# A change to a kernel

A Trainium2 kernel in Tile for eight cores. Each change is traced through the code before it is run; then its result is given, and at the end why.

## The inputs

From the reference program:

~~~python
D_MODEL = 1024
BATCH = 1
SEQ = 256
DEPTH = 2
HEAD_DIM = 128
MOBA_HEADS = 4
RET_HEADS = 4
MOBA_BLOCK = 256
MOBA_TOPK = 3
MOBA_QCHUNK = 32
RET_CHUNK = 128
CONV_WIDTH = 3
PEER_HEADS = 8
PEER_NKEYS = 128
PEER_NEXPERTS = PEER_NKEYS * PEER_NKEYS
PEER_TOPK = 16
PEER_DKEY = 256
PEER_TOKCHUNK = 128
ROPE_THETA = 10000.0
EPS = 1e-6
N_EVEN = (DEPTH + 1) // 2
N_ODD = DEPTH // 2
MOBA_W = MOBA_HEADS * HEAD_DIM
RET_W = RET_HEADS * HEAD_DIM
EVEN_SPLITS = (MOBA_W, MOBA_W, MOBA_W, RET_W, RET_W, RET_W, RET_W)
EVEN_IN = sum(EVEN_SPLITS)
EVEN_OUT_IN = MOBA_W + RET_W
kernel_name = "moba_retention_shortconv_peer_hybrid"
_drawn_inputs = setup_float32
def setup_float32(seed: int = 0) -> dict:
    key = jax.random.key(0)
    ks = jax.random.split(key, 16)
    f32 = jnp.float32
    nrm = lambda k, shape, sc: jax.random.normal(k, shape, f32) * sc
    return {
        "x": nrm(ks[0], (BATCH, SEQ, D_MODEL), 1.0),
        "norm_mix": 1.0 + nrm(ks[1], (DEPTH, D_MODEL), 0.02),
        "norm_ffn": 1.0 + nrm(ks[2], (DEPTH, D_MODEL), 0.02),
        "even_w_in": nrm(ks[3], (N_EVEN, D_MODEL, EVEN_IN), D_MODEL ** -0.5),
        "even_w_out": nrm(ks[4], (N_EVEN, EVEN_OUT_IN, D_MODEL), EVEN_OUT_IN ** -0.5),
        "odd_w_in": nrm(ks[5], (N_ODD, D_MODEL, 3 * D_MODEL), D_MODEL ** -0.5),
        "odd_conv": nrm(ks[6], (N_ODD, CONV_WIDTH, D_MODEL), CONV_WIDTH ** -0.5),
        "odd_w_out": nrm(ks[7], (N_ODD, D_MODEL, D_MODEL), D_MODEL ** -0.5),
        "peer_w_q": nrm(ks[8], (DEPTH, D_MODEL, PEER_HEADS * PEER_DKEY), D_MODEL ** -0.5),
        "peer_sub_keys": nrm(ks[9], (DEPTH, PEER_HEADS, 2, PEER_NKEYS, PEER_DKEY // 2), (PEER_DKEY // 2) ** -0.5),
        "peer_u": nrm(ks[10], (DEPTH, PEER_NEXPERTS, D_MODEL), D_MODEL ** -0.5),
        "peer_v": nrm(ks[11], (DEPTH, PEER_NEXPERTS, D_MODEL), 0.1),
        "final_norm": 1.0 + nrm(ks[12], (D_MODEL,), 0.02),
    }
def setup_float32(seed=0):
    import zlib
    import numpy as np
    out = dict(_drawn_inputs(seed))
    spreads = {}
    factors = {'norm_ffn': 5.115, 'final_norm': 2.886}
    for name, (base, spread) in spreads.items():
        noise = np.random.default_rng([zlib.crc32(name.encode()), seed]).standard_normal(out[name].shape)
        drawn = base * np.exp(spread * noise) if base else spread * noise
        out[name] = __import__('jax').numpy.asarray(drawn.astype(out[name].dtype))
    for name, factor in factors.items():
        out[name] = (out[name] * factor).astype(out[name].dtype)
    return out
def setup_inputs():
    return {k: jnp.asarray(v).astype(jnp.bfloat16) for k, v in setup_float32(0).items()}
~~~

## The kernel

This version passes the check below. Lines that stand in the diff are not repeated here, as marked.

~~~python
import ml_dtypes
import numpy as np
import concourse.bass as bass
from concourse import mybir
F32 = mybir.dt.float32
BF = mybir.dt.bfloat16
U32 = mybir.dt.uint32
AF = mybir.ActivationFunctionType
OP = mybir.AluOpType
AX = mybir.AxisListType
RG = [list(range(8))]
CORES = ("core_a", "core_b", "hbm")
EPS = 1e-6
SCALE = 128 ** -0.5
def input_shard_spec():
    return {
        "even_w_out": (None, CORES, None),
        "odd_w_out": (None, CORES, None),
        "odd_conv": (None, None, CORES),
        "peer_u": (None, CORES, None),
        "peer_v": (None, CORES, None),
    }
def _tables():
    p = np.arange(128)
    t = np.arange(256)
# ... lines 26 to 32 stand in the diff
    dec = np.zeros((8, 128, 2, 256))
    flags = np.zeros((8, 128, 2))
    for c in range(8):
        if c < 4:
            flags[c, :, 0] = 1.0
        else:
            flags[c, :, 1] = 1.0
            g = 1.0 - 2.0 ** (-5.0 - (c - 4))
            dec[c] = np.where(m <= n, g ** np.maximum(n - m, 0) * SCALE, 0.0)
    percore = np.concatenate([dec.reshape(8, 128, 512), flags], 2)
    sel = (p[:, None, None] % 16 + 16 * np.arange(2)[None, :, None] == np.arange(32)[None, None, :])
# ... lines 44 to 50 stand in the diff
        [f(np.eye(128)), f(sel), f(np.tile(t[None, :128], (128, 1))), f(blk), f(tsel), f(hm), f(cmask)], 1
    )
    return cf, cb.astype(ml_dtypes.bfloat16), percore.astype(np.float32)
def kernel(tc, ins, outs):
    nc = tc.nc
    out = outs[0]
    V, A, P, T = nc.vector, nc.scalar, nc.gpsimd, nc.tensor
    cf_np, cb_np, pc_np = _tables()
    cf_d = nc.inline_tensor(cf_np, name="cf")
    cb_d = nc.inline_tensor(cb_np, name="cb")
    pc_d = nc.inline_tensor(pc_np, name="pcc")
    pid = nc.partition_id()
    base = pid * 128 + (pid // 4) * 1024
    gbase = (pid % 4) * 128 + 3072
    with (
        tc.sbuf_pool(name="c", bufs=1) as cp,
        tc.sbuf_pool(name="tab", bufs=1) as tb,
        tc.sbuf_pool(name="w", bufs=1) as wp,
        tc.psum_pool(name="ps", bufs=2) as ps,
    ):
        def bank(tag, dt=F32):
            return ps.tile([128, 512 if dt == F32 else 1024], dt, name=tag, tag=tag)
# ... lines 73 to 84 stand in the diff
            return w0[:, bass.ds(off, n)].rearrange("(k p) c -> p k c", p=128)
        for s, o in ((0, 0), (1, 512), (2, 1024)):
            ld(out=win[:, :, s, :], in_=wcols(base + o, 128))
# ... lines 88 to 110 stand in the diff
        dec = pcs[:, 0:512].rearrange("p (a m) -> p a m", a=2)
        fm = pcs[:, 512:513]
        fr = pcs[:, 513:514]
        ones = cp.tile([128, 128], F32, name="ones")
# ... lines 115 to 123 stand in the diff
        vt = [[None] * 4, [None] * 4]
# ... lines 125 to 148 stand in the diff
            if ev[0] % 2:
                V.tensor_copy(out=o, in_=i)
            else:
                A.copy(out=o, in_=i)
        def prep_keys(l):
            keysT[l] = tb.tile([128, 128, 16], BF, name="kT", tag="kT", bufs=1)
            for g in range(2):
                b_ = bank("tp", BF)
# ... lines 157 to 184 stand in the diff
        rs0 = sb("rs0", [2])
        for a in range(2):
            b_ = bank("tp", BF)
            for k in range(8):
                T.transpose(b_[:, 128 * k : 128 * k + 128], x_sb[:, a, 128 * k : 128 * k + 128], idb)
            V.tensor_tensor(
                out=xT0[:, :, 128 * a : 128 * a + 128], in0=b_[:].rearrange("p (k t) -> p k t", k=8),
# ... lines 192 to 199 stand in the diff
            V.tensor_scalar(out=diag[:, a, :], in0=idb, scalar1=rs0[:, a : a + 1], scalar2=None, op0=OP.mult)
            T.matmul(rrow[:, 128 * a : 128 * a + 128], ones[:], diag[:, a, :], start=True, stop=True)
        csr = sb("csr", [2, 256], tag="O1", bufs=2)
        V.tensor_tensor(out=csr[:], in0=rrow[:, 0:256].unsqueeze(1).to_broadcast([128, 2, 256]), in1=cf[:, 0:512].rearrange("p (c t) -> p c t", c=2), op=OP.mult)
        qk = []
        for s in range(2):
# ... lines 206 to 219 stand in the diff
        vg = bank("g")
        vg3 = vg[:].rearrange("p (a c) -> p a c", a=2)
        v_sb = sb("v_sb", [2, 128], BF)
        gr = sb("gr", [2, 128], tag="O2", bufs=2)
        for a in range(2):
            for k in range(8):
# ... lines 226 to 273 stand in the diff
                out=oT[:, :, 4 * a : 4 * a + 4, :].rearrange("p t s a -> p s t a"),
                in_=tpb[:, 0:128].rearrange("p (s t a) -> p s t a", s=4, t=2),
            )
        def exchange(dst, src, **kw):
            with tc.collective(replica_groups=RG, shared_outs=[dst], sems=1) as cc:
                (recv,) = cc.sems
                inc = cc.remote_dma_broadcast_einops(dst, src, remote_sem=recv, **kw)
                cc.wait_inc(recv, inc, acquire=[dst])
        def scatter_half(bb):
            part = sb("part", [1024], BF, bufs=2)
            V.tensor_copy(out=part[:, 0:512], in_=bb[0][:])
            A.copy(out=part[:, 512:1024], in_=bb[1][:])
            rec = sb("rec", [1024], BF, bufs=2)
            exchange(rec[:], part[:], rearrange="R (S a) x -> S (R a) x")
            return rec
        def project_out(zT, w_):
            recs = []
            for t in range(2):
                bb = [bank("r" if t == 0 else "g") for _ in range(2)]
                for d in range(2):
                    T.matmul(bb[d][:], zT[:, t].rearrange("p s a -> p (s a)"), w_[:, 512 * d : 512 * d + 512], start=True, stop=True)
                recs.append(scatter_half(bb))
            return recs
        def add_T(recs, h_old):
            h = sb("hT", [8, 32], bufs=2)
            b_ = bank("tp")
            b3 = b_[:, 0:256].rearrange("p (k t) -> p k t", k=8)
            for t in range(2):
                for k in range(8):
                    T.matmul(b3[:, k, 16 * t : 16 * t + 16], recs[t][:, 128 * k : 128 * k + 128], sel[:, 0, 0:16], start=True, stop=True)
            V.tensor_tensor(out=h[:], in0=b3, in1=h_old, op=OP.add)
            return h
        def norm_T(h, j, lo):
            sq = sb("sq", [8, 32], tag="hsq")
            A.activation(out=sq[:], in_=h[:], func=AF.Square)
            b2 = bank("tp")
            for k in range(8):
                T.matmul(b2[:, 0:32], onem[:], sq[:, k, :], start=k == 0, stop=k == 7)
            hg = sb("hg", [8, 32], tag="c")
            V.tensor_tensor(out=hg[:], in0=h[:], in1=gsf[:, j, :].unsqueeze(2).to_broadcast([128, 8, 32]), op=OP.mult)
            rw = sb("rw", [32])
            rsq(rw[:], b2[:, 0:32])
            xh = sb("xh", [8, 32], BF)
            V.tensor_tensor(out=xh[:], in0=hg[:], in1=rw[:].unsqueeze(1).to_broadcast([128, 8, 32]), op=OP.mult)
            xa = sb("xa", [8, 256], BF, tag="xT")
            exchange(xa[:], xh[:].rearrange("p k t -> p (k t)"), repeat="R p f -> S p R f")
            xhl = None
            if lo:
                xhl = sb("xhl", [8, 2, 32], BF)
                V.tensor_tensor(out=hg[:], in0=hg[:], in1=rw[:].unsqueeze(1).to_broadcast([128, 8, 32]), op=OP.mult)
                A.copy(out=xhl[:, :, 0, :], in_=xh[:])
                V.tensor_tensor(out=xhl[:, :, 1, :], in0=hg[:], in1=xh[:], op=OP.subtract)
            return xhl, xa[:].rearrange("p r (k t a) -> p k t r a", k=8, t=2)
        def peer(l, xhl, xa):
# ... lines 328 to 365 stand in the diff
            lay = bank("g")
            for r in range(2):
                V.tensor_tensor(
                    out=LI[:, r].rearrange("p v (h a) -> p v h a", h=4),
                    in0=ixf[:, r].unsqueeze(2).to_broadcast([128, 2, 4, 16]),
                    in1=blk.unsqueeze(1).to_broadcast([128, 2, 4, 16]), op=OP.mult,
                )
                for p_ in range(2):
                    T.matmul(lay[64 * r : 64 * r + 64, 32 * p_ : 32 * p_ + 32], LI[:, r, p_, :], tsel, start=True, stop=True)
            las = sb("las", [2, 32], BF)
            A.copy(out=las[:].rearrange("p a b -> p (a b)"), in_=lay[:, 0:64])
            c_ = sb("c_", [2, 16, 16], tag="part2")
            for r in range(2):
                P.tensor_tensor(
                    out=c_[:, r], in0=et[:, r, 0, :].unsqueeze(2).to_broadcast([128, 16, 16]),
                    in1=et[:, r, 1, :].unsqueeze(1).to_broadcast([128, 16, 16]), op=OP.mult,
                )
            cd = sb("cd", [2, 54])
            o = 0
            for a0, na, nb in ((0, 1, 16), (1, 1, 8), (2, 2, 5), (4, 4, 3), (8, 8, 1)):
                V.tensor_tensor(
                    out=cd[:, :, o : o + na * nb].rearrange("p r (a b) -> p r a b", a=na),
                    in0=et[:, :, 0, a0 : a0 + na].unsqueeze(3).to_broadcast([128, 2, na, nb]),
                    in1=et[:, :, 1, 0:nb].unsqueeze(2).to_broadcast([128, 2, na, nb]), op=OP.mult,
                )
                o += na * nb
            tt = sb("tt", [2, 16])
            for r in range(2):
                V.max(out=tt[:, r, 0:8], in_=cd[:, r, :])
                V.match_replace(out=cd[:, r, :], in_to_replace=tt[:, r, 0:8], in_values=cd[:, r, :], imm_value=-1.0)
                V.max(out=tt[:, r, 8:16], in_=cd[:, r, :])
            z = sb("z", [2])
            V.tensor_reduce(out=z[:], in_=tt[:], axis=AX.X, op=OP.add)
            V.reciprocal(out=z[:], in_=z[:])
            tz = sb("tz", [2, 32], BF)
# ... lines 401 to 406 stand in the diff
                V.tensor_tensor(
                    out=L[:, r].rearrange("p a (h b) -> p a h b", h=4),
                    in0=cm[:, r].unsqueeze(2).to_broadcast([128, 16, 4, 16]),
                    in1=blk.unsqueeze(1).to_broadcast([128, 16, 4, 16]), op=OP.mult,
                )
                for a in range(16):
                    T.matmul(ctb[64 * r : 64 * r + 64, 32 * a : 32 * a + 32], L[:, r, a, :], tz[:, r, :], start=True, stop=True)
            ct = sb("ct", [32, 16], BF)
            A.copy(out=ct[:], in_=ctb[:].rearrange("p (a t) -> p t a", a=16))
            gts = []
            for half in range(2):
# ... lines 418 to 464 stand in the diff
                        T.matmul(bb[d][:], hid[i // 4][:, i % 4, t].rearrange("p r a -> p (r a)"), vt[l][i // 4][:, i % 4, 512 * d : 512 * d + 512], start=i == 0, stop=i == 15)
                recs.append(scatter_half(bb))
            return recs
        recs = project_out(oT, wo[0])
        win1 = cp.tile([128, 8, 3, 128], BF, name="win1", tag="win")
# ... lines 470 to 478 stand in the diff
        for k in range(8):
# ... lines 480 to 497 stand in the diff
        for s in (1, 2, 0):
            o = b1[:, 256 * s : 256 * s + 256] if s < 2 else b2[:, 0:256]
            for k in range(8):
                T.matmul(o, win1[:, k, s, :], xn1[:, k], start=k == 0, stop=k == 7)
        cg = sb("cg", [256], tag="W", bufs=3)
        A.copy(out=cg[:], in_=b1[:, 256:512])
        uu = sb("uu", [258], tag="W", bufs=3)
        V.memset(uu[:, 0:2], 0.0)
        V.tensor_tensor(out=uu[:, 2:258], in0=b2[:, 0:256], in1=cg[:], op=OP.mult)
        y = sb("y", [256], tag="W", bufs=3)
        V.tensor_scalar(out=y[:], in0=uu[:, 0:256], scalar1=cwf[:, 0:1], scalar2=None, op0=OP.mult)
        V.scalar_tensor_tensor(out=y[:], in0=uu[:, 1:257], scalar=cwf[:, 1:2], in1=y[:], op0=OP.mult, op1=OP.add)
        V.scalar_tensor_tensor(out=y[:], in0=uu[:, 2:258], scalar=cwf[:, 2:3], in1=y[:], op0=OP.mult, op1=OP.add)
        zT = sb("zT", [2, 8, 16], BF, tag="oT")
        for t in range(2):
            V.tensor_tensor(
                out=zT[:, t], in0=b1[:, 0:256].rearrange("p (s t a) -> p t s a", s=8, t=2)[:, t],
# ... lines 515 to 522 stand in the diff
            T.matmul(hnb[32 * (k // 2) : 32 * (k // 2) + 32, 128 * (k % 2) : 128 * (k % 2) + 128], h[:, k, :], idf[:], start=True, stop=True)
        hn = sb("hn", [256], tag="W", bufs=3)
        V.tensor_copy(out=hn[:], in_=hnb[:, 0:256])
        b_ = bank("tp")
        for q in range(4):
            for t in range(2):
                T.matmul(b_[32 * q : 32 * q + 32, 0:256], sel[:, t, :], recs[t][:, 256 * q : 256 * q + 256], start=t == 0, stop=t == 1)
        V.tensor_tensor(out=hn[:], in0=b_[:, 0:256], in1=hn[:], op=OP.add)
        s_ = sb("hs", [1])
        A.activation(out=junk[:, 0:256], in_=hn[:], func=AF.Square, accum_out=s_[:])
        b2 = bank("tp")
        T.matmul(b2[:, 0:1], onesb, s_[:], start=True, stop=True)
        rsq(s_[:], b2[:, 0:1])
        fin = sb("fin", [256], BF, tag="hx0")
        V.scalar_tensor_tensor(out=fin[:], in0=hn[:], scalar=s_[:], in1=gfin[:], op0=OP.mult, op1=OP.mult)
        fa = sb("fa", [8, 256], BF, tag="xT")
        exchange(fa[:], fin[:], repeat="R p f -> S p R f")
        o4 = out[0].rearrange("(r t) (q f) -> q t r f", r=8, q=4)
        for q in range(4):
            (nc.sync if q % 2 else nc.scalar).dma_start(out=o4[q], in_=fa[32 * q : 32 * q + 32, :, :])
~~~

## The check

Each version is built for the chip and then run in the instruction-level simulator with its race detector on. The run must end, and the outputs must be finite and agree with the reference within bounds. A version can fail by a data race, a semaphore race, a deadlock, NaN or inf, wrong values, a read of memory that it has not written, or a refusal by the build. The simulator fills memory that was never written with NaN and refuses most reads of bytes that still belong to an earlier tile. Tile gives a tile its slot at its first write; tiles of one tag take their slots in the order in which the code first writes them, while other ready work may be reordered; a deadlock over slots is found when the kernel is built.

## Change 1, to the kernel above

~~~diff
--- before.py
+++ after.py
@@ -26,7 +26,7 @@
     inv = 10000.0 ** (-np.arange(64, dtype=np.float32) / 64)
     ang = (t.astype(np.float32)[None, :] * inv[:, None].astype(np.float32)).astype(np.float64)
     cos, sin = np.cos(ang), np.sin(ang)
-    rope = np.stack([np.concatenate([cos, cos], 0), np.concatenate([-sin, sin], 0)], 1)
+    rope = np.stack([np.concatenate([cos, cos], 0), np.concatenate([sin, -sin], 0)], 1)
     n = (np.arange(2)[None, :, None] * 128 + p[:, None, None])
     m = t[None, None, :]
     cmask = np.where(m <= n, 0.0, -1e30)
@@ -44,7 +44,7 @@
     onesb = (p[:, None] % 32 == p[None, :] % 32) / 1024.0
     blk = (p[:, None, None] // 32 == np.arange(4)[None, :, None]) * np.ones((1, 1, 16))
     tsel = (p[:, None] % 32 == np.arange(32)[None, :])
-    hm = (p[:, None] // 16 == np.arange(8)[None, :])
+    hm = (p[:, None, None] // 16 == np.arange(8)[None, :, None]) * np.ones((1, 1, 16))
     f = lambda a: np.ascontiguousarray(a.reshape(a.shape[0], -1), dtype=np.float32)
     cf = np.concatenate([f(rope), f(onesb)], 1)
     cb = np.concatenate(
@@ -73,12 +73,15 @@
         def sb(name, shape, dt=F32, tag=None, bufs=1):
             return wp.tile([128, *shape], dt, name=name, tag=tag or name, bufs=bufs)
         ld = nc.sync.dma_start
+        idt = cp.tile([128, 128], BF, name="idt")
+        ld(out=idt[:], in_=cb_d[:, 0:128])
         x_sb = sb("x_sb", [2, 1024], BF, tag="Gs", bufs=2)
-        ld(out=x_sb[:], in_=ins["x"][0].rearrange("(a p) d -> p a d", p=128))
-        cb = cp.tile([128, cb_np.shape[1]], BF, name="cb_sb")
-        ld(out=cb[:], in_=cb_d[:, :])
-        gs = cp.tile([128, 4, 8], BF, name="gs")
-        ld(out=gs[:, 0, :], in_=ins["norm_mix"][0].rearrange("(k p) -> p k", p=128))
+        for a in range(2):
+            ld(out=x_sb[:, a, :], in_=ins["x"][0][128 * a : 128 * a + 128, :])
+        grow = wp.tile([35, 128], BF, name="grow", tag="grow")
+        for j, src in enumerate((ins["norm_mix"][0], ins["norm_ffn"][0], ins["norm_mix"][1], ins["norm_ffn"][1])):
+            nc.scalar.dma_start(out=grow[8 * j : 8 * j + 8, :], in_=src.rearrange("(k p) -> k p", p=128))
+        nc.scalar.dma_start(out=grow[32:35, :], in_=ins["odd_conv"][0])
         win = cp.tile([128, 8, 4, 128], BF, name="win", tag="win")
         w0 = ins["even_w_in"][0]
         def wcols(off, n):
@@ -88,23 +91,20 @@
         cf = cp.tile([128, cf_np.shape[1]], F32, name="cf_sb")
         ld(out=cf[:], in_=cf_d[:, :])
         ld(out=win[:, :, 3, :], in_=wcols(gbase, 128))
-        pcs = cp.tile([128, 514], F32, name="pcs")
+        cb = cp.tile([128, cb_np.shape[1] - 128], BF, name="cb_sb")
+        ld(out=cb[:], in_=cb_d[:, 128:])
+        pcs = wp.tile([128, 514], F32, name="pcs", tag="iot8")
         ld(out=pcs[:], in_=pc_d[bass.ds(pid, 1)].rearrange("o p f -> (o p) f"))
         wo = [cp.tile([128, 1024], BF, name=nm) for nm in ("even_w_out", "odd_w_out")]
-        ld(out=wo[0][:], in_=ins["even_w_out"][0])
         xown = wp.tile([32, 1024], BF, name="xown", tag="part2")
-        ld(out=xown[:], in_=ins["x"][0][bass.ds(pid * 32, 32), :])
-        for j, src in ((1, ins["norm_ffn"][0]), (2, ins["norm_mix"][1]), (3, ins["norm_ffn"][1])):
-            nc.scalar.dma_start(out=gs[:, j, :], in_=src.rearrange("(k p) -> p k", p=128))
         gfin = cp.tile([128, 256], BF, name="gfin")
-        cw = cp.tile([128, 3], BF, name="cw")
-        idb = cb[:, 0:128]
-        sel = cb[:, 128:192].rearrange("p (a t) -> p a t", a=2)
-        iot = cb[:, 192:320]
-        blk = cb[:, 320:384].rearrange("p (h a) -> p h a", h=4)
-        tsel = cb[:, 384:416]
-        hm = cb[:, 416:424]
-        cmask = cb[:, 424:936].rearrange("p (a m) -> p a m", a=2)
+        idb = idt[:]
+        sel = cb[:, 0:64].rearrange("p (a t) -> p a t", a=2)
+        iot = cb[:, 64:192]
+        blk = cb[:, 192:256].rearrange("p (h a) -> p h a", h=4)
+        tsel = cb[:, 256:288]
+        hm = cb[:, 288:416].rearrange("p (h a) -> p h a", h=8)
+        cmask = cb[:, 416:928].rearrange("p (a m) -> p a m", a=2)
         cosT = cf[:, 0:256]
         sinT = cf[:, 256:512]
         onesb = cf[:, 512:640]
@@ -115,9 +115,11 @@
         V.memset(ones[:], 1.0)
         onem = cp.tile([128, 128], F32, name="onem")
         V.memset(onem[:], 1.0 / 1024)
-        epsT = cp.tile([128, 1], F32, name="epsT")
-        V.memset(epsT[:], EPS)
-        gsf = cp.tile([128, 4, 8], F32, name="gsf")
+        gcol = cp.tile([128, 35], F32, name="gcol")
+        gsf = gcol[:, 0:32].rearrange("p (j k) -> p j k", j=4)
+        mhalf = cp.tile([128, 32], F32, name="mhalf")
+        V.memset(mhalf[:], -0.5)
+        tiny = cp.tile([128, 1], F32, name="tiny")
         idf = cp.tile([128, 128], F32, name="idf")
         uT = [[None] * 16, [None] * 16]
         keysT = [None, None]
@@ -125,24 +127,22 @@
         un = [[None] * 8, [None] * 8]
         kn = [None, None]
         wqt = [[None] * 8, [None] * 8]
-        def load_u(l):
+        def load_u(l, c):
             src = ins["peer_u"][l].rearrange("(c i p) d -> c p i d", p=128, i=2)
-            for c in range(8):
-                un[l][c] = tb.tile([128, 2, 1024], BF, name="un", tag="un", bufs=2)
-                ld(out=un[l][c][:], in_=src[c])
+            un[l][c] = tb.tile([128, 2, 1024], BF, name="un", tag="un", bufs=2)
+            ld(out=un[l][c][:], in_=src[c])
         def load_v(l):
             src = ins["peer_v"][l].rearrange("(c i p) d -> c p i d", p=128, i=4)
             for c in range(4):
                 vt[l][c] = tb.tile([128, 4, 1024], BF, name="v", tag="v", bufs=4)
-                ld(out=vt[l][c][:], in_=src[c])
+                for i in range(2):
+                    ld(out=vt[l][c][:, 2 * i : 2 * i + 2], in_=src[c][:, 2 * i : 2 * i + 2])
         def load_keys(l):
             kn[l] = sb("kn", [16, 128], BF, tag="L")
             ld(out=kn[l][:], in_=ins["peer_sub_keys"][l].rearrange("h q (a b) d -> (h q a) b d", b=16))
-        def load_wq(l):
-            src = ins["peer_w_q"][l].rearrange("(k p) c -> k p c", p=128)
-            for k in range(8):
-                wqt[l][k] = tb.tile([128, 2048], BF, name="wq", tag="wq", bufs=8)
-                ld(out=wqt[l][k][:], in_=src[k])
+        def load_wq(l, k):
+            wqt[l][k] = tb.tile([128, 2048], BF, name="wq", tag="wq", bufs=8)
+            ld(out=wqt[l][k][:], in_=ins["peer_w_q"][l][128 * k : 128 * k + 128, :])
         ev = [0]
         def evac(o, i):
             ev[0] += 1
@@ -157,28 +157,36 @@
                 for i in range(8):
                     T.transpose(b_[:, 128 * i : 128 * i + 128], kn[l][:, 8 * g + i, :], idb)
                 evac(keysT[l][:, :, 8 * g : 8 * g + 8].rearrange("p m b -> p b m"), b_[:].rearrange("p (b m) -> p b m", b=8))
-        def prep_u(l):
-            for i in range(16):
-                b_ = bank("tp", BF)
-                for k in range(8):
-                    T.transpose(b_[:, 128 * k : 128 * k + 128], un[l][i // 2][:, i % 2, 128 * k : 128 * k + 128], idb)
-                uT[l][i] = tb.tile([128, 8, 128], BF, name="uT", tag="uT", bufs=16)
-                evac(uT[l][i][:].rearrange("p a b -> p (a b)"), b_[:])
+        def prep_u(l, i):
+            b_ = bank("tp", BF)
+            for k in range(8):
+                T.transpose(b_[:, 128 * k : 128 * k + 128], un[l][i // 2][:, i % 2, 128 * k : 128 * k + 128], idb)
+            uT[l][i] = tb.tile([128, 8, 128], BF, name="uT", tag="uT", bufs=16)
+            evac(uT[l][i][:].rearrange("p a b -> p (a b)"), b_[:])
+        upos = [0, 0]
+        def prep_next(l, n):
+            for _ in range(n):
+                if upos[l] < 16:
+                    prep_u(l, upos[l])
+                    upos[l] += 1
         load_keys(0)
-        load_wq(0)
-        load_u(0)
+        for c in range(8):
+            load_u(0, c)
+            if c == 1:
+                ld(out=wo[0][:], in_=ins["even_w_out"][0])
+                ld(out=xown[:], in_=ins["x"][0][bass.ds(pid * 32, 32), :])
+            load_wq(0, c)
         load_v(0)
         ld(out=wo[1][:], in_=ins["odd_w_out"][0])
-        nc.scalar.dma_start(out=cw[:], in_=ins["odd_conv"][0].rearrange("w c -> c w"))
         for q in range(4):
-            nc.scalar.dma_start(
-                out=gfin[32 * q : 32 * q + 32, :],
-                in_=ins["final_norm"][256 * q : 256 * q + 256].partition_broadcast(32),
-            )
-        def rsq(o, i, scale=1.0):
-            A.activation(out=o, in_=i, func=AF.Ln, scale=scale, bias=epsT[0 : i.shape[0], :])
-            A.activation(out=o, in_=o, func=AF.Exp, scale=-0.5)
-        V.tensor_copy(out=gsf[:, 0, :], in_=gs[:, 0, :])
+            ld(out=gfin[32 * q : 32 * q + 32, :], in_=ins["final_norm"][256 * q : 256 * q + 256].partition_broadcast(32))
+        def rsq(o, i):
+            V.tensor_scalar(out=o, in0=i, scalar1=EPS, scalar2=None, op0=OP.add)
+            P.tensor_tensor(out=o, in0=o, in1=mhalf[:, 0 : o.shape[-1]], op=OP.pow)
+        gb = bank("tp", BF)
+        T.transpose(gb[:, 0:35], grow[:], idb[0:35, 0:35])
+        V.tensor_copy(out=gcol[:], in_=gb[:, 0:35])
+        A.activation(out=tiny[:], in_=ones[:, 0:1], func=AF.Exp)
         ss = sb("ss", [2])
         junk = sb("junk", [256], BF)
         xT0 = sb("xT0", [8, 256], BF, tag="xT")
@@ -192,8 +200,8 @@
                 in1=gsf[:, 0, :].unsqueeze(2).to_broadcast([128, 8, 128]), op=OP.mult,
             )
             jk = sb("jk", [1024], BF, tag="rec", bufs=2)
-            A.activation(out=jk[:], in_=x_sb[:, a, :], func=AF.Square, accum_out=ss[:, a : a + 1])
-        rsq(rs0[:], ss[:], 1.0 / 1024)
+            A.activation(out=jk[:], in_=x_sb[:, a, :], func=AF.Square, scale=1.0 / 32, accum_out=ss[:, a : a + 1])
+        rsq(rs0[:], ss[:])
         rrow = bank("h")
         diag = sb("diag", [2, 128], tag="sg")
         for a in range(2):
@@ -206,14 +214,11 @@
             b_ = bank("r")
             for k in range(8):
                 T.matmul(b_[:, 0:256], win[:, k, s, :], xT0[:, k, :], start=k == 0, stop=k == 7)
-            b2_ = bank("h")
-            for hf in range(2):
-                for k in range(8):
-                    T.matmul(b2_[64 * hf : 64 * hf + 64, 0:256], win[:, k, s, 64 - 64 * hf : 128 - 64 * hf], xT0[:, k, :], start=k == 0, stop=k == 7)
             t1 = sb("t1", [256], tag="W", bufs=3)
             t2 = sb("t2", [256], tag="W", bufs=3)
             V.tensor_tensor(out=t1[:], in0=b_[:, 0:256], in1=csr[:, 0, :], op=OP.mult)
-            V.tensor_tensor(out=t2[:], in0=b2_[:, 0:256], in1=csr[:, 1, :], op=OP.mult)
+            for lo, hi in ((0, 64), (64, 0)):
+                V.tensor_tensor(out=t2[lo : lo + 64, :], in0=b_[hi : hi + 64, 0:256], in1=csr[hi : hi + 64, 1, :], op=OP.mult)
             r_ = sb(f"qk{s}", [256], BF)
             V.tensor_tensor(out=r_[:], in0=t1[:], in1=t2[:], op=OP.add)
             qk.append(r_)
@@ -226,48 +231,62 @@
                 T.matmul(vg3[:, a, :], xT0[:, k, 128 * a : 128 * a + 128], win[:, k, 2:4, :].rearrange("p a b -> p (a b)"), start=k == 0, stop=k == 7)
             A.activation(out=v_sb[:, a, :], in_=vg3[:, a, 0:128], func=AF.Copy, scale=rs0[:, a : a + 1])
             A.activation(out=gr[:, a, :], in_=vg3[:, a, 128:256], func=AF.Copy, scale=rs0[:, a : a + 1])
-        sg = sb("sg_", [2, 128], tag="sg")
-        V.tensor_scalar(out=sg[:], in0=gr[:], scalar1=-40.0, scalar2=None, op0=OP.max)
-        A.activation(out=sg[:], in_=sg[:], func=AF.Exp, scale=-1.0)
-        A.activation(out=sg[:], in_=sg[:], func=AF.Ln, bias=1.0)
-        A.activation(out=sg[:], in_=sg[:], func=AF.Exp, scale=-1.0)
-        V.tensor_tensor(out=sg[:], in0=sg[:], in1=gr[:], op=OP.mult)
         oT = sb("oT", [2, 8, 16], BF, tag="oT")
+        st = [{}, {}]
         for a in range(2):
             M = 128 * (a + 1)
-            b_ = bank("r")
-            T.matmul(b_[:, 0:M], qk[0][:, 128 * a : 128 * a + 128], qk[1][:, 0:M], start=True, stop=True)
+            st[a]["s"] = bank("r")
+            T.matmul(st[a]["s"][:, 0:M], qk[0][:, 128 * a : 128 * a + 128], qk[1][:, 0:M], start=True, stop=True)
+        prep_keys(0)
+        for a in range(2):
+            M = 128 * (a + 1)
+            b_ = st[a]["s"]
             sm = sb("sm", [256], tag="W", bufs=3)
             V.tensor_tensor(out=sm[:, 0:M], in0=b_[:, 0:M], in1=cmask[:, a, 0:M], op=OP.add)
             nm = sb("nm", [1], bufs=2)
             V.tensor_reduce(out=nm[:], in_=sm[:, 0:M], axis=AX.X, op=OP.max)
             V.tensor_scalar(out=nm[:], in0=nm[:], scalar1=-SCALE, scalar2=None, op0=OP.mult)
-            pe = sb("pe", [256], tag="c")
+            pe = sb("pe", [256], tag=("c", "hsq")[a])
             sum_ = sb("sum", [1], bufs=2)
             A.activation(out=pe[:, 0:M], in_=sm[:, 0:M], func=AF.Exp, scale=SCALE, bias=nm[:], accum_out=sum_[:])
-            p2 = sb("p2", [256], tag="hsq")
-            V.tensor_tensor(out=p2[:, 0:M], in0=b_[:, 0:M], in1=dec[:, a, 0:M], op=OP.mult)
+            st[a].update(pe=pe, sum=sum_)
+        prep_next(0, 2)
+        sg = sb("sg_", [2, 128], tag="sg")
+        A.activation(out=sg[:], in_=gr[:], func=AF.Tanh, scale=0.5)
+        for a in range(2):
+            M = 128 * (a + 1)
+            p2 = sb("p2", [256], tag="W", bufs=3)
+            V.tensor_tensor(out=p2[:, 0:M], in0=st[a]["s"][:, 0:M], in1=dec[:, a, 0:M], op=OP.mult)
             rf = sb("rf", [1], bufs=2)
-            V.reciprocal(out=rf[:], in_=sum_[:])
+            V.reciprocal(out=rf[:], in_=st[a]["sum"][:])
             V.tensor_tensor(out=rf[:], in0=rf[:], in1=fm, op=OP.mult)
             pb = sb("pb", [256], BF, tag="qhi", bufs=2)
-            V.scalar_tensor_tensor(out=pb[:, 0:M], in0=pe[:, 0:M], scalar=rf[:], in1=p2[:, 0:M], op0=OP.mult, op1=OP.add)
+            V.scalar_tensor_tensor(out=pb[:, 0:M], in0=st[a]["pe"][:, 0:M], scalar=rf[:], in1=p2[:, 0:M], op0=OP.mult, op1=OP.add)
             tpb = bank("tp", BF)
             for m in range(a + 1):
                 T.transpose(tpb[:, 128 * m : 128 * m + 128], pb[:, 128 * m : 128 * m + 128], idb)
             pT = sb("pT", [256], BF, tag="qlo", bufs=2)
             V.tensor_copy(out=pT[:, 0:M], in_=tpb[:, 0:M])
+            st[a]["pT"] = pT
+        V.scalar_tensor_tensor(out=sg[:], in0=sg[:], scalar=1.0, in1=gr[:], op0=OP.add, op1=OP.mult)
+        prep_next(0, 1)
+        for a in range(2):
             ob = bank("g")
+            st[a]["o"] = ob
             for m in range(a + 1):
-                T.matmul(ob[:, 0:128], pT[:, 128 * m : 128 * m + 128], v_sb[:, m, :], start=m == 0, stop=m == a)
+                T.matmul(ob[:, 0:128], st[a]["pT"][:, 128 * m : 128 * m + 128], v_sb[:, m, :], start=m == 0, stop=m == a)
             os_ = sb("os", [1], bufs=2)
-            A.activation(out=junk[:, 0:128], in_=ob[:, 0:128], func=AF.Square, accum_out=os_[:])
-            rsq(os_[:], os_[:], 1.0 / 128)
-            V.tensor_tensor(out=os_[:], in0=os_[:], in1=fr, op=OP.mult)
+            A.activation(out=junk[:, 0:128], in_=ob[:, 0:128], func=AF.Square, scale=128**-0.5, accum_out=os_[:])
+            rsq(os_[:], os_[:])
+            st[a]["os"] = os_
+        prep_next(0, 1)
+        for a in range(2):
+            os_ = st[a]["os"]
+            V.tensor_scalar(out=os_[:], in0=os_[:], scalar1=fr, scalar2=0.5, op0=OP.mult, op1=OP.mult)
             ff = sb("ff", [128], tag="qb", bufs=2)
             V.tensor_scalar(out=ff[:], in0=sg[:, a, :], scalar1=os_[:], scalar2=fm, op0=OP.mult, op1=OP.add)
             og = sb("og", [128], BF, bufs=2)
-            V.tensor_tensor(out=og[:], in0=ob[:, 0:128], in1=ff[:], op=OP.mult)
+            V.tensor_tensor(out=og[:], in0=st[a]["o"][:, 0:128], in1=ff[:], op=OP.mult)
             tpb = bank("tp", BF)
             T.transpose(tpb[:, 0:128], og[:], idb)
             V.tensor_copy(
@@ -328,38 +347,64 @@
             tv = sb("tv", [2, 2, 16])
             ix = sb("ix", [2, 2, 16], U32)
             kt = keysT[l][:].rearrange("p (hq a) b -> p hq (a b)", a=8)
-            for p_ in (1, 0):
-                for r in range(2):
-                    qb_ = bank("r")
-                    for i in range(4):
-                        hp = 2 * (4 * r + i) + p_
+            hid = [sb("hid", [4, 2, 8, 16], BF, bufs=4) for _ in range(4)]
+            hpos = [0]
+            def H(n):
+                for _ in range(n):
+                    i2 = hpos[0]
+                    hpos[0] += 1
+                    if i2 >= 8:
+                        return
+                    hb = bank("h")
+                    for i in (2 * i2, 2 * i2 + 1):
                         for k in range(8):
-                            T.matmul(qb_[:, 64 * i : 64 * i + 64], wqt[l][k][:, 128 * hp : 128 * hp + 128], xhl[:, k].rearrange("p z t -> p (z t)"), start=k == 0, stop=k == 7)
-                    q4 = qb_[:, 0:256].rearrange("p (i z t) -> p i z t", i=4, z=2)
-                    ql = sb("ql", [4, 32], tag="qb", bufs=2)
-                    A.copy(out=ql[:], in_=q4[:, :, 1, :])
-                    qf = sb("qf", [4, 32], tag="qf", bufs=2)
-                    V.tensor_tensor(out=qf[:], in0=q4[:, :, 0, :], in1=ql[:], op=OP.add)
-                    qh = sb("qh", [4, 32], BF, tag="qhi", bufs=2)
-                    V.tensor_copy(out=qh[:], in_=qf[:])
-                    qlo = sb("qlo", [4, 32], BF, tag="qlo", bufs=2)
-                    V.tensor_tensor(out=qlo[:], in0=qf[:], in1=qh[:], op=OP.subtract)
-                    scb = bank("g")
-                    for i in range(4):
-                        hp = 2 * (4 * r + i) + p_
-                        for z_, qq in enumerate((qh, qlo)):
-                            T.matmul(scb[32 * i : 32 * i + 32, 0:128], qq[:, i, :], kt[:, hp, :], start=z_ == 0, stop=z_ == 1)
-                    sc = sb("sc", [128], tag="sc", bufs=4)
-                    A.copy(out=sc[:], in_=scb[:, 0:128])
-                    s2 = sb("s2", [128], tag="s2", bufs=2)
-                    V.max(out=tv[:, r, p_, 0:8], in_=sc[:])
-                    V.match_replace(out=s2[:], in_to_replace=tv[:, r, p_, 0:8], in_values=sc[:], imm_value=-3e38)
-                    V.max(out=tv[:, r, p_, 8:16], in_=s2[:])
-                    V.max_index(out=ix[:, r, p_, 0:8], in_max=tv[:, r, p_, 0:8], in_values=sc[:])
-                    V.max_index(out=ix[:, r, p_, 8:16], in_max=tv[:, r, p_, 8:16], in_values=s2[:])
+                            T.matmul(hb[:, 256 * (i % 2) : 256 * (i % 2) + 256], uT[l][i][:, k, :], xa[:, k], start=k == 0, stop=k == 7)
+                    A.activation(
+                        out=hid[i2 // 2][:, 2 * (i2 % 2) : 2 * (i2 % 2) + 2].rearrange("p i t r a -> p (i t r a)"),
+                        in_=hb[:], func=AF.Gelu,
+                    )
+            def queries(p_, r):
+                qb_ = bank("r")
+                for i in range(4):
+                    hp = 2 * (4 * r + i) + p_
+                    for k in range(8):
+                        T.matmul(qb_[:, 64 * i : 64 * i + 64], wqt[l][k][:, 128 * hp : 128 * hp + 128], xhl[:, k].rearrange("p z t -> p (z t)"), start=k == 0, stop=k == 7)
+                q4 = qb_[:, 0:256].rearrange("p (i z t) -> p i z t", i=4, z=2)
+                ql = sb("ql", [4, 32], tag="qb", bufs=2)
+                A.copy(out=ql[:], in_=q4[:, :, 1, :])
+                qf = sb("qf", [4, 32], tag="qf", bufs=2)
+                V.tensor_tensor(out=qf[:], in0=q4[:, :, 0, :], in1=ql[:], op=OP.add)
+                qh = sb("qh", [4, 32], BF, tag="qhi", bufs=2)
+                V.tensor_copy(out=qh[:], in_=qf[:])
+                qlo = sb("qlo", [4, 32], BF, tag="qlo", bufs=2)
+                V.tensor_tensor(out=qlo[:], in0=qf[:], in1=qh[:], op=OP.subtract)
+                return qh, qlo
+            def scores(p_, r, qq2):
+                scb = bank("g")
+                for i in range(4):
+                    hp = 2 * (4 * r + i) + p_
+                    for z_, qq in enumerate(qq2):
+                        T.matmul(scb[32 * i : 32 * i + 32, 0:128], qq[:, i, :], kt[:, hp, :], start=z_ == 0, stop=z_ == 1)
+                sc = sb("sc", [128], tag="sc", bufs=4)
+                A.copy(out=sc[:], in_=scb[:, 0:128])
+                s2 = sb("s2", [128], tag="s2", bufs=2)
+                V.max(out=tv[:, r, p_, 0:8], in_=sc[:])
+                V.match_replace(out=s2[:], in_to_replace=tv[:, r, p_, 0:8], in_values=sc[:], imm_value=-3e38)
+                V.max(out=tv[:, r, p_, 8:16], in_=s2[:])
+                V.max_index(out=ix[:, r, p_, 0:8], in_max=tv[:, r, p_, 0:8], in_values=sc[:])
+                V.max_index(out=ix[:, r, p_, 8:16], in_max=tv[:, r, p_, 8:16], in_values=s2[:])
+            chunks = [(p_, r) for p_ in (1, 0) for r in range(2)]
+            q_prev = None
+            for c in range(5):
+                q_now = queries(*chunks[c]) if c < 4 else None
+                if c:
+                    scores(*chunks[c - 1], q_prev)
+                q_prev = q_now
             et = sb("et", [2, 2, 16])
             V.tensor_tensor(out=et[:], in0=tv[:], in1=tv[:, :, :, 0:1].to_broadcast([128, 2, 2, 16]), op=OP.subtract)
             A.activation(out=et[:], in_=et[:], func=AF.Exp)
+            A.activation(out=tiny[:], in_=ones[:, 0:1], func=AF.Gelu)
+            H(2)
             ixf = sb("ixf", [2, 2, 16], BF)
             V.tensor_copy(out=ixf[:], in_=ix[:])
             LI = sb("LI", [2, 2, 64], BF)
@@ -401,6 +446,7 @@
             cm = sb("cm", [2, 16, 16], BF)
             L = sb("L", [2, 16, 64], BF, tag="L")
             ctb = bank("r")
+            H(2)
             for r in range(2):
                 V.scalar_tensor_tensor(out=cm[:, r], in0=c_[:, r], scalar=tt[:, r, 15:16], in1=c_[:, r], op0=OP.is_ge, op1=OP.mult)
                 V.tensor_scalar(out=tz[:, r, :], in0=tsel, scalar1=z[:, r : r + 1], scalar2=None, op0=OP.mult)
@@ -418,47 +464,40 @@
                 Gs = sb("Gs", [128, 16], BF, bufs=2)
                 for g2 in range(2):
                     t0 = 16 * half + 8 * g2
-                    O1 = sb("O1", [8, 128], BF, bufs=2)
-                    O2 = sb("O2", [8, 128], BF, bufs=2)
+                    O1 = sb("O1", [128, 8], BF, bufs=2)
+                    O2 = sb("O2", [128, 8], BF, bufs=2)
                     Cb = sb("Cb", [8, 8, 16], BF, bufs=2)
                     for p_, o_ in ((1, O2), (0, O1)):
                         V.tensor_tensor(
-                            out=o_[:], in0=iot.unsqueeze(1).to_broadcast([128, 8, 128]),
-                            in1=las[:, p_, t0 : t0 + 8].unsqueeze(2).to_broadcast([128, 8, 128]), op=OP.is_equal,
+                            out=o_[:], in0=iot8[:], in1=las[:, p_, t0 : t0 + 8].unsqueeze(1).to_broadcast([128, 128, 8]), op=OP.is_equal,
                         )
                     V.tensor_tensor(
                         out=Cb[:], in0=ct[:, t0 : t0 + 8, :].unsqueeze(2).to_broadcast([128, 8, 8, 16]),
-                        in1=hm.unsqueeze(1).unsqueeze(3).to_broadcast([128, 8, 8, 16]), op=OP.mult,
+                        in1=hm.unsqueeze(1).to_broadcast([128, 8, 8, 16]), op=OP.mult,
                     )
                     for g4 in range(2):
                         wb_ = bank("r")
                         for i in range(4):
-                            T.matmul(wb_[:, 128 * i : 128 * i + 128], Cb[:, 4 * g4 + i].rearrange("p h a -> p (h a)"), O2[:, 4 * g4 + i, :], start=True, stop=True)
+                            T.matmul(wb_[:, 128 * i : 128 * i + 128], Cb[:, 4 * g4 + i].rearrange("p h a -> p (h a)"), O2[:, :, 4 * g4 + i], start=True, stop=True)
                         W = sb("W", [4, 128], BF, tag="W", bufs=3)
                         V.tensor_copy(out=W[:].rearrange("p a b -> p (a b)"), in_=wb_[:])
                         gp = bank("g")
                         for i in range(4):
-                            T.matmul(gp[:, 128 * i : 128 * i + 128], W[:, i, :], O1[:, 4 * g4 + i, :], start=True, stop=True)
+                            T.matmul(gp[:, 128 * i : 128 * i + 128], W[:, i, :], O1[:, :, 4 * g4 + i], start=True, stop=True)
                         tl = 8 * g2 + 4 * g4
                         A.copy(out=Gs[:, :, tl : tl + 4].rearrange("p i t -> p t i"), in_=gp[:].rearrange("p (t i) -> p t i", t=4))
                 GT = sb("GT", [8, 16, 16], BF, bufs=2)
                 exchange(GT[:].rearrange("p r i t -> p r (i t)"), Gs[:].rearrange("p (s i) t -> p s (i t)", s=8), rearrange="R p S x -> S p R x")
                 gts.append(GT)
-            hid = [sb("hid", [4, 2, 8, 16], BF, bufs=4) for _ in range(4)]
-            for i2 in range(8):
-                hb = bank("h")
-                for i in (2 * i2, 2 * i2 + 1):
-                    for k in range(8):
-                        T.matmul(hb[:, 256 * (i % 2) : 256 * (i % 2) + 256], uT[l][i][:, k, :], xa[:, k], start=k == 0, stop=k == 7)
-                A.activation(
-                    out=hid[i2 // 2][:, 2 * (i2 % 2) : 2 * (i2 % 2) + 2].rearrange("p i t r a -> p (i t r a)"),
-                    in_=hb[:], func=AF.Gelu,
-                )
+            H(8)
+            A.activation(out=tiny[:], in_=ones[:, 0:1], func=AF.Exp)
             recs = []
             for t in range(2):
                 for c in range(4):
-                    for i in range(4):
-                        V.tensor_tensor(out=hid[c][:, i, t], in0=hid[c][:, i, t], in1=gts[t][:, :, 4 * c + i, :], op=OP.mult)
+                    V.tensor_tensor(
+                        out=hid[c][:, :, t], in0=hid[c][:, :, t],
+                        in1=gts[t][:, :, 4 * c : 4 * c + 4, :].rearrange("p r i a -> p i r a"), op=OP.mult,
+                    )
                 bb = [bank("r" if t == 0 else "g") for _ in range(2)]
                 for i in range(16):
                     for d in range(2):
@@ -470,9 +509,13 @@
         w1 = ins["odd_w_in"][0].rearrange("(k p) c -> p k c", p=128)
         for s in range(3):
             ld(out=win1[:, :, s, :], in_=w1[:, :, bass.ds(pid * 128 + 1024 * s, 128)])
-        load_wq(1)
+        load_u(1, 0)
+        load_u(1, 1)
+        for k in range(8):
+            load_wq(1, k)
         load_keys(1)
-        load_u(1)
+        for c in range(2, 8):
+            load_u(1, c)
         load_v(1)
         hx0 = sb("hx0", [8, 32], BF)
         b_ = bank("tp", BF)
@@ -480,18 +523,20 @@
             T.transpose(b_[:, 32 * k : 32 * k + 32], xown[:, 128 * k : 128 * k + 128], idb[0:32, 0:32])
         V.tensor_copy(out=hx0[:].rearrange("p k t -> p (k t)"), in_=b_[:, 0:256])
         V.tensor_copy(out=idf[:], in_=idb)
-        V.tensor_copy(out=gsf[:, 1:4, :], in_=gs[:, 1:4, :])
-        prep_keys(0)
-        prep_u(0)
+        iot8 = sb("iot8", [128, 8], BF)
+        V.tensor_copy(out=iot8[:], in_=iot.unsqueeze(2).to_broadcast([128, 128, 8]))
+        prep_next(0, 5)
         h = add_T(recs, hx0[:])
+        prep_next(0, 3)
         xhl, xa = norm_T(h, 1, True)
+        prep_next(0, 16)
         recs = peer(0, xhl, xa)
         prep_keys(1)
-        prep_u(1)
+        prep_next(1, 4)
         h = add_T(recs, h[:])
         _, xa = norm_T(h, 2, False)
-        cwf = sb("cwf", [3])
-        V.tensor_copy(out=cwf[:], in_=cw[:])
+        prep_next(1, 4)
+        cwf = gcol[:, 32:35]
         b1 = bank("r")
         b2 = bank("g")
         xn1 = xa.rearrange("p k t r a -> p k r t a")
@@ -515,8 +560,10 @@
                 in1=y[:].rearrange("p (s t a) -> p t s a", s=8, t=2)[:, t], op=OP.mult,
             )
         recs = project_out(zT, wo[1])
+        prep_next(1, 4)
         h = add_T(recs, h[:])
         xhl, xa = norm_T(h, 3, True)
+        prep_next(1, 16)
         recs = peer(1, xhl, xa)
         hnb = bank("tp")
         for k in range(8):
~~~

### Trace

1. The hunks, in order.
- Tables: rope rows swap signs; `hm` becomes 8x16.
- Loads: `idt` is split from `cb`, x is loaded by halves, and `grow` [35,128] replaces `gs` and `cw`.
- `pcs` moves to tag "iot8"; the `cb` offsets shift.
- `gcol`, `mhalf` and `tiny` replace `gsf`, `epsT` and `cw`.
- Loads of u and wq go chunk by chunk and interleave; `prep_u` goes index by index through `prep_next`.
- `rsq` becomes VectorE add plus GpSimd pow; the Square scales change.
- The rotated projection `b2_` is replaced by a partition-shifted multiply.
- Attention is split into phases with state `st`, and the gate uses Tanh.
- `peer`: query and score stages are pipelined, `H` is hoisted, O1/O2 are transposed, and the gating product is merged.
- Layer-1 loads and prep are reordered.

2. Table columns. The widths are 128, 64, 128, 64, 32, 128 (new `hm`) and 512, which sum to 1056. With the first 128 in `idt`, `cb` has 928 columns, and the views end at 64, 192, 256, 288, 416 and 928. Every slice matches its table, and `idb = idt[:]` is loaded by the first DMA.

3. Does the rope sign still agree? Formerly rows 0-63 of `b2_` held projection rows 64-127, times -sin. Now `t2[0:64]` takes `b_[64:128]` times `csr[64:128, 1]`, and that table half is now -sin. The other half takes `b_[0:64]` times +sin. Both inputs start at one partition (64, 64, then 0, 0), only one is PSUM, and the two writes cover all 128 rows of `t2` before `r_` reads them. The product is the same.

4. `grow`: rows 8j+k hold elements 128k..128k+127 of vector j, and rows 32-34 hold the core's [3,128] share of `odd_conv`. All 35 rows are written. The transpose uses `idb[0:35, 0:35]`, with output `gb[:, 0:35]` in BF. The Trainium skill's PSUM page says a 2-byte transpose writes pairs as words and that an odd count zeroes the half-word after the last element. That is column 35, and only 0:35 is copied. Column 8j+k of `gcol` is gamma j at 128k+p, as `gsf[:, j, k]` needs, and columns 32-34 serve `cwf`.

5. `rsq`. The callers give `rs0` [128,2], `os_` [128,1], `rw` [128,32] and `s_` [128,1]; `mhalf` is 32 wide, so each slice fits. The PSUM operand `b2` is read by `V.tensor_scalar` only; GpSimd sees SBUF on all three operands, which respects the PSUM rule that it cannot touch that memory. The dropped scales reappear: (x/32)^2 sums to x^2/1024, and 128**-0.5 squared is 1/128. The other two callers had no scale. The Trainium skill does not say whether GpSimd evaluates pow, so that point carries some residual doubt.

6. Gate: silu(g) = 0.5 g (1 + tanh(g/2)). The code forms (tanh+1)*gr, and the 0.5 sits in `scalar2=0.5` on `os_`, ahead of `ff = sg*os + fm`. On attention cores fr = 0 and ff = 1. Equal to before.

7. Slots in attention, two at a time. `st[a]["s"]` takes both "r" banks until `p2` has read them; nothing between asks for "r". `ob` for a=0 and a=1 fills "g"; the second reuses `vg`'s bank after the Copy reads. `pT` (qlo), `pb` (qhi), `sum`, `rf` and `os` have two slots each. `pe` uses "c" and "hsq", one slot per a. "W" has three: sm0, sm1, p2 of a=0, p2 of a=1; the fourth needs sm0's slot, already read by its Exp. No tile waits on a later one.

8. Can the "un" loads lock the sync queue? There are two slots. Before chunk 2 the queue holds kn, un0, wq0, un1, wo[0], `xown` and wq1, plus the earlier tables. Chunk 2 waits for prep 0 and 1, and chunk 3 for prep 2 and 3. Attention contains 2+1+1 = 4 preps, all from un0 and un1. `prep_next(0, 5)` covers 4-8, using chunks 2-4; chunk 4 needs only prep 0-3. Then 9-11, and lastly 12-15; chunk 7 waits for prep 10 and 11. Of the loads in that loop, `project_out` and `add_T` take data only from wo[0] and `xown`, queued ahead of chunk 2; `add_T` also takes its "tp" bank after preps 4-8, which use chunks 2-4. No cycle there.

9. Layer 1 has a sharper case: `kn[1]` and peer(0)'s `L` share the single "L" slot, with `kn[1]` first. `L` therefore waits for `prep_keys(1)`, which stands later in the code. It needs "kT" (freed by peer(0)'s scores) and "tp", which printed peer lines never take. The newly preceding u(1,0) and u(1,1) need only preps 12-15, done from code before peer(0). Queries and scores do not touch `L`, so `prep_keys(1)` can go first. Chunk u(1,2) is queued after the keys, and its wait on prep 0-1 of layer 1 needs uT slots freed by the first H(2), which does not need `L` either.

10. `peer` pipeline: queries(c) is written ahead of scores(c-1), so two qh/qlo pairs live; queries(2) reuses pair 0 after scores(0). At c=4 only scores(3) runs. H calls: 2, 2, 8 give i2 = 0..7, then the return at 8; all four `hid` tiles are filled before the gating. "h" has two banks, used by nothing else there.

11. One-hot layout: `iot8` is written before peer(0) into `pcs`'s slot (2048 of 2056 bytes), after the last reads through `dec`, `fm` and `fr` in attention. `O2[:, :, 4*g4+i]` is [128,128] with step 8, the same matrix as before. In the merged product `hid[c][:, :, t]` is [128,4,8,16], and the rearranged GT slice is p i r a, the same shape. `tiny` is only written, from initialised `ones`.

12. Weighing: no printed line yields a wrong number, an unwritten read or a cycle. The riskiest access is the "L"/"un" slot order, closed by `prep_keys(1)` needing only queries, scores and free "tp" banks. The GpSimd pow remains the main uncertainty. The forecast is that the version passes.

Verdict before the run: it passes the check (chance of passing: 85 in 100).

### Result

The version was refused by the build.

~~~text
ValueError: Not enough space for pool "w" with 81.0625 kb per partition, max_allocated=0 in MemoryType.SB. There was 80.96875 kb per partition left
Pool allocated at kernel.py:77
~~~

## Trying a fix

The build found pool "w" asking for 81.0625 kb per partition with 80.96875 kb left: 0.09375 kb, or 96 bytes, too much. With slots rounded up to 32 bytes, pool "c" shrinks by 1792 bytes: `pcs` gives up 2080, while `idt`, `gcol`, `mhalf` and `tiny` outweigh the small tiles dropped. Pool "w" gains 2080 for tag "iot8" and 256 for the new tag "grow", and loses 32 for `cwf`. Both together grow by 512. `grow` sets it off: it keeps 256 bytes of its own throughout, yet is last read by the transpose into `gb`. A repair must free 96 bytes. Tag "hsq" has one 1024-byte slot, first needed, in printed lines, by the second `pe`, after that transpose, so `grow` can borrow it with its dtype and loads unchanged.

~~~diff
--- before.py
+++ after.py
@@ -79,5 +79,5 @@
         for a in range(2):
             ld(out=x_sb[:, a, :], in_=ins["x"][0][128 * a : 128 * a + 128, :])
-        grow = wp.tile([35, 128], BF, name="grow", tag="grow")
+        grow = wp.tile([35, 128], BF, name="grow", tag="hsq")
         for j, src in enumerate((ins["norm_mix"][0], ins["norm_ffn"][0], ins["norm_mix"][1], ins["norm_ffn"][1])):
             nc.scalar.dma_start(out=grow[8 * j : 8 * j + 8, :], in_=src.rearrange("(k p) -> k p", p=128))
~~~

Dropping the tag "grow" takes 256 bytes from pool "w", to 80.8125 kb against 80.96875 kb, which leaves 160 bytes. The 256-byte tile fits the 1024-byte "hsq" slot, and the second `pe` waits only for an early transpose that depends on nothing later, so no cycle over slots arises. The remaining risk is what the refusal hid: the GpSimd pow, the 35-row transpose, and the order of the "un" and "L" loads. None shows a fault in the printed lines. Chance of passing: 82 in 100.

The patched version passed the check.

The run confirms that the freed 256 bytes are enough and that the borrowed "hsq" slot brings no deadlock, race or wrong value in the simulator; the patched version was not run on a chip. The patch cures the fault for the check. It gives up no part of the change: the second `pe` merely waits for the transpose of `grow`. The 512-byte slot of `hx0`, first written after attention, would also have held `grow`.

## Why change 1 failed

The rule that decides the case: a pool must fit in what the earlier pools leave, and each tag of a pool takes `bufs` times its largest tile, used or not. The rule comes from the message and from the printed shapes, which add up to it. Pool "tab" is unchanged, so by the same sum the passing kernel had 416 bytes spare. That margin alone protected it.

On a chip. The build refuses this version, so no program exists and nothing reaches a chip.

The trace in hindsight. No step added up space. Step 11 came nearest: "`iot8` is written before peer(0) into `pcs`'s slot (2048 of 2056 bytes)". It checked that the two tiles fit one slot, but not that this slot is new to pool "w". Step 4 checked the contents of `grow` without its size. Step 12 then concluded from orders and values alone.

The printed shapes give 19,328 bytes for "c", 110,592 for "tab" and 83,008 for "w", together 212,928. That is 64 bytes under 208 KiB, where the Trainium skill's SBUF page gives only about 208 KiB as usable. The message implies a limit of 212,832, which is 160 less than 208 KiB. The sum would have made refusal the leading risk; the message then fixes the limit to the byte.

The doubt in step 5 about GpSimd pow was not a fault under this check: the patched version keeps that line and passes.

Step 8 has a false clause that did no harm: "chunk 4 needs only prep 0-3". Tag "un" has two slots, so chunk 4 takes the slot of chunk 2 and waits for prep 4 and 5. Both stand in the same `prep_next(0, 5)` ahead of prep 8, the first to read chunk 4, so no cycle follows.

To carry over. When a change moves tiles between pools, gives a tile a new tag, enlarges the largest tile of a tag or raises `bufs`, add up every pool in padded bytes per partition. Treat a total above 208 KiB less about 160 bytes, the gap that the message implies here, as a likely refusal; the kernel before the change stands 576 bytes under 208 KiB and the patched version 320.
